# A change to a kernel

A Trainium2 kernel in Tile. Each change is traced through the code before it is run; then its result is given, and at the end why.

## The inputs

From the reference program:

~~~python
D_MODEL = 1024
BATCH = 1
SEQ = 512
DEPTH = 1
HEAD_DIM = 64
MEM_LEN = 256
GRID_W = 64
NA_HEADS = D_MODEL // (2 * HEAD_DIM)
NA_WIN_ROWS = 8
NA_WIN_COLS = 16
DIL_PAIRS = ((128, 1), (512, 4), (2048, 16))
DIL_GROUPS = len(DIL_PAIRS)
DIL_HEADS_PER_GROUP = D_MODEL // (4 * HEAD_DIM)
DIL_HEADS = DIL_GROUPS * DIL_HEADS_PER_GROUP
DIL_BLOCK = 128
MEM_HEADS = 4
T5_BUCKETS = 32
T5_MAX_DIST = 1024
N_GROUPS = 4
EXPERTS_PER_GROUP = 8
N_EXPERTS = N_GROUPS * EXPERTS_PER_GROUP
TOP_K = 2
D_EXPERT = D_MODEL // 2
MOE_BLOCK = 256
EPS = 1e-6
NEG_INF = -1e30
NA_W = NA_HEADS * HEAD_DIM
DIL_W = DIL_HEADS * HEAD_DIM
DIL_OUT_W = DIL_HEADS_PER_GROUP * HEAD_DIM
MEM_W = MEM_HEADS * HEAD_DIM
IN_COLS = 3 * NA_W + 3 * DIL_W + MEM_W
MIX_W = NA_W + DIL_OUT_W + MEM_W
IN_SPLITS = (NA_W, 2 * NA_W, 3 * NA_W, 3 * NA_W + DIL_W, 3 * NA_W + 2 * DIL_W, 3 * NA_W + 3 * DIL_W)
kernel_name = 'hybrid_natten_dilated_memory_hmoe_encoder'
_drawn_inputs = setup_inputs
def setup_inputs(seed: int = 0) -> dict:
    key = jax.random.key(seed)
    ks = jax.random.split(key, 18)
    f32 = jnp.float32
    def nrm(k, shape, sc):
        return jax.random.normal(k, shape, f32) * sc
    L = DEPTH
    return {
        'x': nrm(ks[0], (BATCH, SEQ, D_MODEL), 1.0),
        'mem': nrm(ks[1], (BATCH, MEM_LEN, D_MODEL), 1.0),
        'g_mix': 1.0 + nrm(ks[2], (L, D_MODEL), 0.02),
        'w_in': nrm(ks[3], (L, D_MODEL, IN_COLS), D_MODEL ** -0.5),
        'qk_gain': 1.0 + nrm(ks[4], (L, 3, 2, HEAD_DIM), 0.02),
        'na_rpb': nrm(ks[5], (L, NA_HEADS, 2 * NA_WIN_ROWS - 1, 2 * NA_WIN_COLS - 1), 0.1),
        't5_table': nrm(ks[6], (T5_BUCKETS, DIL_HEADS), 0.1),
        'g_mem': 1.0 + nrm(ks[7], (L, D_MODEL), 0.02),
        'w_mem_kv': nrm(ks[8], (L, D_MODEL, 2 * MEM_W), D_MODEL ** -0.5),
        'w_out': nrm(ks[9], (L, MIX_W, D_MODEL), MIX_W ** -0.5),
        'g_ffn': 1.0 + nrm(ks[10], (L, D_MODEL), 0.02),
        'w_r1': nrm(ks[11], (L, D_MODEL, N_GROUPS), D_MODEL ** -0.5),
        'b_r1': nrm(ks[12], (L, N_GROUPS), 0.01),
        'w_r2': nrm(ks[13], (L, D_MODEL, N_EXPERTS), D_MODEL ** -0.5),
        'b_r2': nrm(ks[14], (L, N_EXPERTS), 0.01),
        'w1': nrm(ks[15], (L, N_EXPERTS, D_MODEL, D_EXPERT), D_MODEL ** -0.5),
        'w3': nrm(ks[16], (L, N_EXPERTS, D_MODEL, D_EXPERT), D_MODEL ** -0.5),
        'w2': nrm(ks[17], (L, N_EXPERTS, D_EXPERT, D_MODEL), D_EXPERT ** -0.5),
    }
def setup_inputs(seed=0):
    import zlib
    import numpy as np
    out = dict(_drawn_inputs(seed))
    spreads = {}
    factors = {'g_mix': 3.76,
     'qk_gain': 4.464,
     'na_rpb': 2.933,
     't5_table': 3.163,
     'g_mem': 8.0,
     'b_r1': 23.648,
     'b_r2': 31.448,
     'g_ffn': 8.0}
    for name, (base, spread) in spreads.items():
        noise = np.random.default_rng([zlib.crc32(name.encode()), seed]).standard_normal(out[name].shape)
        drawn = base * np.exp(spread * noise) if base else spread * noise
        out[name] = jnp.asarray(drawn.astype(out[name].dtype))
    for name, factor in factors.items():
        out[name] = (out[name] * factor).astype(out[name].dtype)
    return out
~~~

## The kernel

This version passes the check below. Parts that the changes do not touch are left out, as marked.

~~~python
import math
from contextlib import ExitStack
import numpy as np
import concourse.bass as bass
import concourse.tile as tile
from concourse import mybir
from concourse.act_sets import SETS
from concourse.masks import make_identity
from concourse._compat import with_exitstack
F32 = mybir.dt.float32
F32R = mybir.dt.float32r
BF16 = mybir.dt.bfloat16
# ... lines 13 to 17 left out
PS = bass.MemoryType.PSUM
DR = bass.MemoryType.DRAM
P = 128
S = 512
D = 1024
KT = D // P
M = 256
NE = 32
NPAIR = 16
CAP = 64
FAR = 1024
# ... lines 29 to 35 stand in the diff
QA, KA, VA, QD, KD, VD, QM = 0, 512, 1024, 1536, 2304, 3072, 3840
@with_exitstack
def tile_encoder(ctx: ExitStack, tc, x, mem, g_mix, g_mem, g_ffk, w_in, w_kv, w_out, gains,
                 na_tab, dil_tab, w_r, b_r, w1, w3, w2, out):
    nc = tc.nc
    V = nc.vector
# ... lines 42 to 48 stand in the diff
        return cst.tile([P, 4, n], F32, name=name, tag="x", padded_shape=[P, 4, D])
    rk = ctx.enter_context(tc.tile_pool(name="rk", bufs=1))
    big = ctx.enter_context(tc.tile_pool(name="big", bufs=1))
    BUFS = {"q": 1, "g": 2, "h": 4, "b": 1, "m": 2, "k0": 1, "k1": 1, "k2": 1, "va": 1}
    x_sb = xtile("x_sb")
    gx = cst.tile([P, KT], F32, name="gx")
    gm = cst.tile([P, KT], F32, name="gm")
    gfk = cst.tile([P, 2, KT], F32, name="gfk")
    gn = cst.tile([P, 6], F32, name="gn")
# ... lines 58 to 63 left out
    ident = cst.tile([P, P], F32, name="ident")
    make_identity(nc, ident)
    keep = ExitStack()
    r1 = keep.enter_context(tc.tile_pool(name="r1", bufs=1))
    def granule(kind, name, dt=F32):
        return big.tile([P, 4, 512], dt, name=name, tag=kind, bufs=BUFS[kind])
# ... lines 70 to 72 left out
    for tag, n in (("kvm", 4), ("qTm", 4), ("dtmp", 2), ("vt", 2), ("vt", 2)):
        r3.tile([P, n * 256], F32, name="place", tag=tag, bufs=2 if tag == "vt" else 1)
    r2 = att_stack.enter_context(tc.tile_pool(name="r2", bufs=1, side="right"))
    for tag, n, bufs in (("sq", 256, 1), ("pr", 512, 4), ("dst", 96, 2), ("rst", 16, 2), ("nat", 32, 2), ("mrg", 48, 2),
                         ("al", 16, 1), ("acl", 16, 2), ("rw", 12, 5), ("st", 8, 6)):
        for _ in range(bufs):
            r2.tile([P, n], F32, name="place", tag=tag, bufs=bufs)
    wr = r2.tile([P, KT, 36], F32, name="wr")
    br = r2.tile([P, 36], F32, name="br")
    lg = r2.tile([P, 4, 36], F32, name="lgt")
    for tag, n, bufs in (("raw", 256, 4), ("pT", 512, 2)):
        for _ in range(bufs):
            r2.tile([P, n], F32, name="place", tag=tag, bufs=bufs)
# ... lines 86 to 105 left out
    def start(q):
        if q and q[0][0]():
            g = q.pop(0)[1]
            active.append(g)
# ... lines 110 to 116 left out
    def phase():
        for g in sorted(active, key=lambda g: urgency.get(g, 5)):
            advance(g)
    def join(g):
        active.append(g)
# ... lines 122 to 134 left out
    def rstd_ops(st):
        return [
            ("V", 0.07, lambda: V.tensor_scalar(st[:, 1], st[:, 0], 1.0 / D, EPS, op0=ALU.mult, op1=ALU.add)),
            ("A", 0.1, lambda: nc.scalar.activation(st[:, 2], st[:, 1], AF.Ln)),
            ("A", 0.1, lambda: nc.scalar.activation(st[:, 2], st[:, 2], AF.Exp, scale=-0.5)),
            ("V", 0.07, lambda: V.tensor_mul(st[:, 3], st[:, 2], st[:, 2])),
            ("V", 0.07, lambda: V.tensor_mul(st[:, 3], st[:, 3], st[:, 1])),
            ("V", 0.07, lambda: V.tensor_scalar(st[:, 3], st[:, 3], -0.5, 1.5, op0=ALU.mult, op1=ALU.add)),
            ("V", 0.07, lambda: V.tensor_mul(st[:, 3], st[:, 3], st[:, 2])),
        ]
    def rstd_end(st):
        for _, _, op in rstd_ops(st):
# ... lines 147 to 149 left out
    first_w = granule("q", "wq", F32R)
    for tag in [f"mix{a}{c}" for a in range(3) for c in "hl"] + [f"w{i}" for i in range(4, 2 * NW)] + ["mix3h", "mix3l"]:
        r1.tile([P, 512], F32R, name="place", tag=tag)
# ... lines 153 to 160 left out
    def halves(src, dst, eng=None):
        nc.scalar.activation(dst[0], src, AF.Copy)
# ... lines 163 to 165 left out
    class Group:
        def __init__(self, src, col, post, order="nat", steps=4, rows=None, dims=False):
            self.src, self.col, self.post, self.order, self.steps, self.dims = src, col, post, order, steps, dims
            self.left, self.rows = steps, hT if rows is None else rows
# ... lines 170 to 173 left out
        def load(self, parts=1):
            self.raw = granule("g", "wc").rearrange("p a (b c) -> p (a b) c", c=2 * P)
            src = self.src[:, self.col:self.col + 2 * P].rearrange("(k p) c -> p k c", p=P)
            for i in range(0, KT, KT // parts):
                ks = slice(i, i + KT // parts)
                nc.sync.dma_start(self.raw[:, ks], src[:, ks])
        def split(self, q, eng=None):
            s = self.raw[:, 2 * q:2 * q + 2]
            h, l = halves(s, pieces(2 * P), eng)
            for k in range(2):
                self.hi.append(h[:, k])
                self.lo.append(l[:, k])
        def tokens(self, a):
            if self.order == "rot":
                return [slice(a * P - 64, a * P + 64)] if a else [slice(0, 64), slice(S - 64, S)]
            return [slice(a * P, (a + 1) * P)]
        def products(self, a):
            if not self.dims:
                p = bank("pj", 2, "pj")
                for n, tok in enumerate(self.tokens(a)):
                    for k in range(KT):
                        amid.pop((a, k), lambda: None)()
                        th, tl = self.rows["h"][k][:, tok], self.rows["l"][k][:, tok]
# ... lines 197 to 199 left out
                        nc.tensor.matmul(o, tl, self.hi[k], start=False, stop=(k == KT - 1))
                return self.post(self, a, p)
            b, half = a // 2, a % 2
            if half == 0:
                self.p = bank("pj", 2, "pj")
            for k in range(4 * half, 4 * half + 4):
                h, l = self.hi[k][:, b * P:(b + 1) * P], self.lo[k][:, b * P:(b + 1) * P]
                th, tl = self.rows["h"][k], self.rows["l"][k]
                nc.tensor.matmul(self.p, h, th, start=(k == 0), stop=False)
                nc.tensor.matmul(self.p, h, tl, start=False, stop=False)
                nc.tensor.matmul(self.p, l, th, start=False, stop=(k == KT - 1))
            return self.post(self, b, self.p) if half else None
# ... lines 212 to 229 left out
    def qk_post(g, a, p, gi, order, rot, fac, dst):
# ... lines 231 to 237 left out
        nc.scalar.activation(raw.rearrange("p h d -> p (h d)"), p[:, 0:2 * P], AF.Copy)
# ... lines 239 to 241 left out
        V.tensor_scalar(w[:, 0], w[:, 0], rr(a), EPS, op0=ALU.mult, op1=ALU.add)
# ... lines 243 to 245 left out
        nc.scalar.activation(w[:, 1], w[:, 1], AF.Exp, scale=-0.5)
# ... lines 247 to 250 left out
        V.tensor_scalar(w[:, 2], w[:, 2], -0.5, 1.5, op0=ALU.mult, op1=ALU.add)
        V.scalar_tensor_tensor(w[:, 2], w[:, 2], r(a), w[:, 1], op0=ALU.mult, op1=ALU.mult)
        V.tensor_tensor(raw, raw, w[:, 2].unsqueeze(2).to_broadcast([P, 4, 64]), op=ALU.mult)
# ... lines 254 to 256 left out
        for hp in range(2):
            nc.tensor.transpose(q[:, hp * P:(hp + 1) * P], raw[:, 2 * hp:2 * hp + 2].rearrange("p h d -> p (h d)"), ident)
        yield 2
        for hp in range(2):
            for d, s in places(dst[:, hp], q[:, hp * P:(hp + 1) * P], a, order, rot):
                nc.scalar.activation(d, s, AF.Copy, scale=gn[:, gi:gi + 1])
        g.left -= 1
    def v_post(g, a, p, fac, dst):
        yield
        yield 1
        nc.scalar.activation(dst, p[:, 0:2 * P], AF.Copy, scale=fac(a))
        g.left -= 1
    def v_edge(g, p):
        yield
        yield 1
        nc.scalar.activation(box_v["d"][0:64, 0, 0:256], p[0:64, 0:256], AF.Copy, scale=fac[0:64, 0, 0, 0:1])
        nc.scalar.activation(box_v["e"][0:64], p[0:64, 256:512].rearrange("p (h d) -> p h d", h=2), AF.Copy,
                             scale=fac[0:64, 2, 0, 0:1])
        g.left -= 1
    def v_turn(g, b, p, order, fac, dst):
        yield
        yield 0
        vt = r3.tile([P, S], F32, name="vt", tag="vt", bufs=2)
        if order == "cls":
            nc.scalar.activation(vt.rearrange("p (j s) -> p s j", j=4), by_tok(p), AF.Copy)
        else:
            d, s = by_col(vt), by_row(p)
            nc.scalar.activation(d[:, :, 8:64], s[:, :, 0:56], AF.Copy)
            nc.scalar.activation(d[:, :, 0:8], s[:, :, 56:64], AF.Copy)
# ... lines 286 to 290 left out
        for i in range(4):
            nc.tensor.transpose(q[:, i * P:(i + 1) * P], vt[:, i * P:(i + 1) * P], ident)
        yield
        V.tensor_tensor(dst, q.rearrange("p (i c) -> p i c", c=P),
                        fac.unsqueeze(2).to_broadcast([P, 4, P]), op=ALU.mult)
        g.left -= 2
    def logits(qT, kT, q0, ks):
        lg = [bank(f"lg{j}", 1, f"lg{j}") for j in range(2)]
        for k0, n, c0 in ks:
            for j in range(2):
                nc.tensor.matmul(lg[j][:, c0:c0 + n], qT[j * 64:(j + 1) * 64, q0:q0 + P],
                                 kT[j * 64:(j + 1) * 64, k0:k0 + n], start=True, stop=True)
        return lg
    def softmax(lg, bias, lo, hi, pr, st, fill=True):
# ... lines 305 to 318 left out
    def transpose_p(pr, cs):
        q = pt("pT")
        for j in range(2):
            for n, (c, w) in enumerate(cs):
                o = (j * len(cs) + n) * P
                nc.tensor.transpose(q[:w, o:o + P], pr[:, j, c:c + w], ident)
# ... lines 325 to 349 left out
        return r2.tile([P, 2, 256], F32, name=name, tag="pr", bufs=NPR)
# ... lines 351 to 353 left out
    def mix_tiles(k):
        t = granule("m", "mixm", F32R)
        for i in range(2):
            mixh[k // 2 * 2 + i], mixl[k // 2 * 2 + i] = t[:, 2 * i], t[:, 2 * i + 1]
    def mix_store(k, src, a=None):
# ... lines 359 to 366 left out
        nc.scalar.activation(h, src, AF.Copy)
        V.tensor_sub(l, src, h)
    def unit(g, place, a, qT, kT, ks, bias, lo, hi, v, vready, after, last, then=None):
# ... lines 370 to 372 left out
        pr = ptile("pr")
# ... lines 374 to 392 left out
        place = slice(place * P, (place + 1) * P)
        pv(acc[:, place], sv, v, chunks(hi))
        yield
        after(acc, place)
        if last:
            turn[0] += 1
    dt = granule("b", "dt")
    qTd, kTd = {}, {}
    dil = {}
    def dil_unit(hp, g, i, left):
        yield from lg_wait(0, 1)
        if g == 0:
# ... lines 405 to 408 left out
            if hp == 0:
                if i == 0:
                    dil["p"] = granule("m", "dp0")
# ... lines 412 to 438 left out
    def dil_merge(hp, box):
# ... lines 440 to 448 left out
        for j in range(4):
            nc.tensor.transpose(q[0:8, j * P:(j + 1) * P], cl[:, j].rearrange("p g h w -> p (g h w)"), ident)
# ... lines 451 to 456 left out
        for i in range(4):
            nc.tensor.transpose(q[:, i * 8:(i + 1) * 8], row[:, i], ident[0:8, 0:8])
# ... lines 459 to 483 left out
        for i in range(4):
            nc.tensor.transpose(q[0:4, i * P:(i + 1) * P], al[:, i], ident)
# ... lines 486 to 491 left out
        for j in range(4):
            nc.tensor.transpose(q[:, j * 4:(j + 1) * 4], row2[:, j], ident[0:4, 0:4])
# ... lines 494 to 496 left out
        box.append((w, acl))
    def dil_pv(hp, g, i, box, turn_of, vready):
# ... lines 499 to 505 left out
        else:
            pr = dil[hp, 1, i]
            V.tensor_mul(pr, pr, acl[:, i].unsqueeze(3).to_broadcast([P, 2, 2, P]))
# ... lines 509 to 515 left out
        else:
            q = pt("pT")
            for n in range(4):
                nc.tensor.transpose(q[:, n * P:(n + 1) * P], pr[:, n // 2, n % 2], ident)
# ... lines 520 to 535 left out
        if i == 3 and g == 1:
            tmp = r3.tile([P, 512], F32, name="dtmp", tag="dtmp", bufs=1)
            nc.scalar.activation(by_tok(tmp).rearrange("p s j -> p j s"), acc.rearrange("p (j s) -> p j s", j=4), AF.Copy)
# ... lines 539 to 548 left out
    def qk_tile(base, key):
        kind = (base in (QA, KA), key)
        if kind not in qk_pairs:
            qk_pairs[kind] = granule(f"k{key}", "qk")
        i = 2 * (base in (KA, KD))
        return qk_pairs[kind][:, i:i + 2]
    hTg = {c: [granule("h", f"hT{c}{j}", F32R) for j in range(2)] for c in "hl"}
    hT = {c: [g[:, k, :] for g in hTg[c] for k in range(4)] for c in "hl"}
    mT2 = {c: [r1.tile([P, 2, M], F32R, name=f"mT{c}{q}", tag=f"mix{q}{c}") for q in range(4)] for c in "hl"}
    mT = {c: [mT2[c][k // 2][:, k % 2, :] for k in range(KT)] for c in "hl"}
# ... lines 559 to 562 left out
    def qk(base, gi, order, rot, dd, key):
        def post(g, a, p):
            if key not in dd:
                dd[key] = qk_tile(base, key)
                if base == QA:
# ... lines 568 to 570 left out
        return Group(w_in, base + key * 256, post)
# ... lines 572 to 578 left out
    def mem_q(g, a, p):
        if "q" not in mm:
            mm["q"] = r3.tile([P, 2, S], F32, name="qTm", tag="qTm")
        return qk_post(g, a, p, 4, "col", False, facs(0), mm["q"])
    def dil_v(w):
        def post(g, a, p):
            if "d" not in box_v:
                t = xtile("vd")
                box_v["d"], box_v["row"], box_v["e"] = t[:, :, 0:768], t[:, :, 768:768 + P], t[:, 0:2, 768 + P:D]
# ... lines 588 to 593 left out
    def na_v(n):
        def post(g, b, p):
            if "a" not in box_v:
                box_v["a"] = granule("va", "va")
# ... lines 598 to 602 left out
    km, vm = Group(w_kv, 0, mem_k, steps=2, rows=mT), Group(w_kv, M, mem_v, steps=2, rows=mT)
# ... lines 604 to 615 left out
    def dil_logits(hp, g):
        for i in range(4):
            soft_q.append((lambda: gk[2 * g].done and (g == 1 or hp == 0 or turn[0] > TM[1]), dil_unit(hp, g, i, left[hp])))
    def mem_unit(hp, a):
        yield from unit(TM[hp], a, a, mm["q"][:, hp], mm["kv"][:, 0, hp], [(0, M, 0)], None, 0, M,
                        lambda c, j: mm["kv"][:, 1, c, (2 * hp + j) * 64:(2 * hp + j + 1) * 64], lambda: vm.done,
                        lambda acc, place: mix_store(6 + hp, acc) if a == 3 else None, a == 3)
# ... lines 623 to 625 left out
    for hp in range(2):
        for a in range(4):
            soft_q.append((lambda: qm.done and km.done and room(), mem_unit(hp, a)))
    dil_logits(1, 0)
    for hp in range(2):
        dil_logits(hp, 1)
        out_q.append((lambda hp=hp: left[hp][0] == 0, dil_merge(hp, boxes[hp])))
        for g in (1, 0):
            for i in range(4):
                out_q.append((lambda hp=hp: bool(boxes[hp]),
# ... lines 636 to 638 left out
    def na_prefetch(n):
        if n < len(na_order) and n not in nab:
            hp, a = na_order[n]
            lo, hi = NA_KEYS[a]
            if not nab:
                box_v["b"] = rk.tile([P, 2, 2, 256], F32, name="nab", tag="G")
# ... lines 645 to 647 left out
    def na_unit(n, hp, a):
        lo, hi = NA_KEYS[a]
        ks = [(384, 128, 0), (0, 64, 128)] if a == 3 else [(128 * a + lo, hi - lo, lo)]
        def after(acc, place):
            mix_store(hp, acc[:, place], a)
            if hp == 3:
                done_last.append(a)
# ... lines 655 to 658 left out
    for n, (hp, a) in enumerate(na_order):
        soft_q.append((lambda hp=hp: ak[hp // 2].done and room(), na_unit(n, hp, a)))
    st = r2.tile([P, 4, 4], F32, name="rst", tag="rst", bufs=2)
    def rows_turn(a):
        q = [bank(f"lg{j}", 1, "rT") if a % 2 else pt("rT") for j in range(2)]
        for k in range(KT):
            nc.tensor.transpose(q[k // 4][:, k % 4 * P:(k % 4 + 1) * P], x_sb[:, a, k * P:(k + 1) * P], ident)
        return q
    def rows_split(a, q, *others):
        others = list(others) + [lambda: None] * 4
        ts = []
        for j in range(2):
            t = r2.tile([P, 2, 256], F32, name="rt", tag="pr", bufs=NPR).rearrange("p a (b c) -> p (a b) c", c=P)
            V.tensor_tensor(t, q[j].rearrange("p (b c) -> p b c", c=P), gx[:, 4 * j:4 * j + 4].unsqueeze(2).to_broadcast([P, 4, P]),
                            op=ALU.mult)
            ts.append(t)
        hl = [[hTg[p][j][:, :, a * P:(a + 1) * P] for p in "hl"] for j in range(2)]
        for j in range(2):
            nc.scalar.activation(hl[j][0], ts[j], AF.Copy)
# ... lines 678 to 681 left out
    def rows_squares(a):
        junk = r2.tile([P, D], BF16, name="junk", tag="pT", bufs=2)
        if a >= 2:
            V.tensor_tensor_reduce(junk, x_sb[:, a], x_sb[:, a], 1.0, 0.0, ALU.mult, ALU.add, st[:, 0, a:a + 1])
        else:
            nc.scalar.activation(junk, x_sb[:, a], AF.Square, accum_out=st[:, 0, a:a + 1])
    rdr = drp.tile([S], F32, name="rdr")
    def fac_now():
        V.tensor_copy(fac[:, 0, 0], rstd_end(st))
        factor(0)
        rows_ready.append(True)
    def rows_late():
# ... lines 694 to 708 left out
        for _ in range(4):
# ... lines 710 to 716 left out
    def factor(n):
        V.scalar_tensor_tensor(fac[:, n, 1], fac[:, n, 0], 1.0 / 64, fac[:, n, 0], op0=ALU.mult, op1=ALU.mult)
    mem_sb = granule("m", "mem_sb")
    ms = [[mem_sb[:, 2 * a + f] for f in range(2)] for a in range(2)]
    def mem_rows():
        for _ in range(3):
# ... lines 723 to 725 left out
        sm = r2.tile([P, 4, 4], F32, name="rst", tag="rst", bufs=2)
# ... lines 727 to 730 left out
        for k in range(0, KT, 2):
# ... lines 732 to 734 left out
            for j in range(2):
                for a in range(2):
                    nc.tensor.transpose(q[:, (2 * j + a) * P:(2 * j + a + 1) * P],
                                        ms[a][(k + j) // 4][:, (k + j) % 4 * P:((k + j) % 4 + 1) * P], ident)
            yield
            for j in range(2):
                s = q[:, j * M:(j + 1) * M]
                nc.scalar.activation(mT["h"][k + j], s, AF.Copy, scale=gm[:, k + j:k + j + 1])
                V.scalar_tensor_tensor(mT["l"][k + j], s, gm[:, k + j:k + j + 1], mT["h"][k + j], op0=ALU.mult, op1=ALU.subtract)
            if k == 2:
                V.tensor_add(sm[:, 0, 0:2], sm[:, 0, 0:2], sm[:, 0, 2:4])
                V.tensor_copy(fac[:, 4, 0, 0:2], rstd_end(sm[:, :, 0:2]))
                V.scalar_tensor_tensor(fac[:, 4, 1, 0:2], fac[:, 4, 0, 0:2], 1.0 / 64, fac[:, 4, 0, 0:2], op0=ALU.mult, op1=ALU.mult)
    def consts_late():
# ... lines 749 to 756 left out
        V.tensor_tensor(wr, wr, gfk[:, 1].unsqueeze(2).to_broadcast([P, KT, 36]), op=ALU.mult)
    def load_x(*rows, n=1):
        for a in rows:
            for c in range(0, D, D // n):
                nc.sync.dma_start(x_sb[:, a, c:c + D // n], x[a * P:(a + 1) * P, c:c + D // n])
    q = pt("warm")
    for k in range(14):
        nc.tensor.transpose(q[:, k % 4 * P:(k % 4 + 1) * P], ident, ident)
# ... lines 765 to 774 left out
    groups[0].split(0)
    def split_rest():
        groups[0].split(2, V)
        groups[0].split(3)
    rows_split(0, q, lambda: groups[0].split(1), *([lambda: None] * 2), split_rest)
# ... lines 780 to 788 left out
    def load_wo(n, hk):
        t = granule("g", "wo")
# ... lines 791 to 800 left out
    def load_w(count=1):
        for _ in range(count):
# ... lines 803 to 808 left out
            kind = RING[n % len(RING)]
            if kind in BUFS:
                t = granule(kind, f"w{w}_{e}_{q}")
            else:
                t = rings[kind].tile([P, 4, 512], F32, name=f"w{w}_{e}_{q}", tag="ring" + kind, bufs=RING.count(kind))
            wt[pr, w, q, h] = t
            if w == 1 and pr == NPAIR - 1 and q == 1:
                for k in (0, 2) if h else ():
                    for i in range(2):
                        nc.sync.dma_start(wt[pr, w, q, i][:, k:k + 2], w3[pr + 16 * i].rearrange("(p k) c -> p k c", k=KT)[:, 4 + k:6 + k, :])
            elif w < 2:
                nc.sync.dma_start(t, (w1, w3)[w][e].rearrange("(p k) c -> p k c", k=KT)[:, 4 * q:4 * q + 4, :])
# ... lines 821 to 837 left out
    for n, g in enumerate(groups):
        for a in range(g.steps):
            def products():
                post = g.products(a)
                if post:
                    active.append(post)
            def before():
# ... lines 845 to 847 left out
                for q in qs:
                    if g is groups[-1]:
                        wo_split(0, 4 + q)
                    else:
                        groups[n + 1].split(q)
                if a == g.steps - 1:
                    loads.pop(0)()
                if n == 5 and a == 0:
                    active.append(consts_late())
            step(products, before)
    for k in (2, 3, 0, 1):
        wo_big[k] = granule("h", "wob", F32R)
    def x_rows(dram, a, n=D):
        return bass.AP(tensor=dram.tensor, offset=dram.offset + 16 * a * D, ap=[[D, 16], [64 * D, 8], [1, n]])
# ... lines 862 to 868 left out
    x1 = xtile("x1")
    for a in range(4):
        nc.scalar.dma_start(x1[:, a], x_rows(x, a))
    def small(name, shape, dt=F32):
        return rk.tile(shape, dt, name=name)
    iota = small("iota", [P, P])
    pos1 = small("pos1", [P, 4])
    down = small("down", [P, 4])
    ones = small("ones", [P, P], BF16)
    upper = small("upper", [P, P], BF16)
    onef = small("onef", [P, 1])
    rst = small("rst", [P, 4, 4])
    sqs = small("sqs", [P, 4, 2])
    O = small("O", [P, 2, 4, NE], BF16)
    places_ = small("places", [P, P])
    eid = small("eid", [P, NE])
    half = small("half", [P, NE], BF16)
    mb = small("mb", [P, 4, NE], BF16)
    rank = small("rank", [P, 4, NE])
# ... lines 888 to 898 stand in the diff
    nc.gpsimd.iota(pos1, pattern=[[P, 4]], base=1, channel_multiplier=1, allow_small_or_imprecise_dtypes=True)
    nc.gpsimd.iota(down, pattern=[[-1, 4]], base=4, channel_multiplier=0, allow_small_or_imprecise_dtypes=True)
    nc.gpsimd.memset(ones, 1.0)
    nc.gpsimd.memset(onef, 1.0)
# ... lines 903 to 909 stand in the diff
            self.eng, self.dur, self.fn, self.deps, self.users = eng, dur, fn, [d for d in deps if d], []
            for d in self.deps:
                d.users.append(self)
            self.start, self.way = None, None
    tasks, block = [], [0]
    def task(eng, dur, fn, *deps):
        tasks.append(Task(eng, dur, fn, deps))
        return tasks[-1]
    def run_tasks():
        LAT = {"P": 0.15, "V": 0.13, "A": 0.2, "G": 0.15}
# ... lines 920 to 926 left out
        while left:
# ... lines 928 to 934 left out
            _, t, at = best
            t.start, end[t] = at, at + t.dur
            free[t.eng] = at + t.dur
            left.remove(t)
            order.append(t)
        for t in order:
            t.fn()
    wop_order = ((0, 1), (0, 0), (1, 1), (2, 1), (3, 1), (1, 0), (2, 0), (3, 0))
    NF = 3
# ... lines 944 to 950 stand in the diff
            V.tensor_add(sl, sl, p)
        def square(a, n):
            junk = r3.tile([P, 512], BF16, name="junk", tag="dtmp", bufs=1)
            nc.scalar.activation(junk, x1[:, a, n * 512:(n + 1) * 512], AF.Square, accum_out=sqs[:, a, n:n + 1])
        def rows(a):
            st = {}
            def turn_x(n):
                st["q", n] = bank("pt", NPT, "tTp")
                for k in range(4):
                    c = n * 512 + k * P
                    nc.tensor.transpose(st["q", n][:, k * P:(k + 1) * P], x1[:, a, c:c + P], ident)
            def copy(n):
                if "tT" not in st:
                    st["tT"] = r3.tile([P, 2, 512], F32, name="tT", tag=("qTm", "kvm")[a % 2])
                nc.scalar.activation(st["tT"][:, n], st["q", n], AF.Copy)
# ... lines 966 to 972 left out
            for n in (1, 0):
                t = task("P", 0.46, lambda n=n: turn_x(n), x_done.get((a, n)), *pt_free[-NPT:][:1] if len(pt_free) >= NPT else ())
                c = task("A", 0.57, lambda n=n: copy(n), t, rl_done.get(a - 2))
                pt_free.append(c)
                rl = task("P", 0.95, lambda n=n: logits_x(n), c, rl, *free_lg.get(a - 2, ()))
            rl_done[a] = rl
            s = rst[:, :, a:a + 1]
            r = s[:, 3]
            w = [task("V", 0.07, lambda: V.tensor_add(s[:, 0], sqs[:, a, 0:1], sqs[:, a, 1:2]), sq_done.get((a, 0)), sq_done.get((a, 1)))]
            for eng, dur, f in rstd_ops(s):
# ... lines 983 to 997 stand in the diff
            def temp(*shape):
                n = used[0]
                used[0] += math.prod(shape)
                s = slice(n, used[0])
                return lambda: st["scr"][:, s].rearrange("p (k e) -> p k e", k=shape[0]) if len(shape) == 2 else st["scr"][:, s]
            d4, bias, ge, mm, d, fm, ps_, ix = temp(4), temp(4), temp(4), temp(16), temp(NE), temp(NE), temp(2), temp(2)
            C, Cg, best, where = temp(2, 16), temp(2, 16), temp(8), temp(8)
            G4, FL, o, g = lg[:, a, 0:4], lg[:, a, 4:36], O[:, :, a], gt[:, :, a]
            def m(i):
                return mm()[:, i:i + 1]
            def v(dur, fn, *deps):
                return task("V", dur, fn, *deps)
# ... lines 1010 to 1013 left out
            t = v(0.15, lambda: V.scalar_tensor_tensor(d4(), G4, m(0), down, op0=ALU.is_equal, op1=ALU.mult), t0)
            t = v(0.1, lambda: V.tensor_reduce(m(1), d4(), axis=AX.X, op=ALU.max), t)
            t = v(0.07, lambda: V.tensor_scalar(bias(), d4(), m(1), NEG, op0=ALU.not_equal, op1=ALU.mult), t)
            t = v(0.11, lambda: V.tensor_tensor(fm().rearrange("p (g e) -> p g e", g=4), FL.rearrange("p (g e) -> p g e", g=4),
                                                bias().unsqueeze(2).to_broadcast([P, 4, 8]), op=ALU.add), t)
# ... lines 1019 to 1022 left out
            def rank_mm():
                st["q"] = bank(f"lg{a % 2}", 1, "rk")[:, 0:NE]
                nc.tensor.matmul(st["q"], ones, half, start=True, stop=False)
# ... lines 1026 to 1029 left out
            rk_ = task("P", 0.15, rank_mm, lgt, o0, o1, *[mb_done[b] for b in range(a)])
            mb_done[a] = v(0.1, lambda: V.tensor_add(mb[:, a], o[:, 0], o[:, 1]), o0, o1)
            t = v(0.14, lambda: V.tensor_mul(d(), mb[:, a], st["q"]), mb_done[a], rk_)
            t = v(0.1, lambda: V.tensor_add(at[:, a:a + 1], d()[:, 0:1], d()[:, 16:17]), t)
            def slots():
                if not Gs:
                    Gs.append(G_tile())
                V.tensor_scalar(Gs[0][:, a], places_, at[:, a:a + 1], None, op0=ALU.is_equal)
            G_last.append(v(0.2, slots, t))
            ge_ = v(0.07, lambda: V.tensor_scalar(ge(), G4, m(0), None, op0=ALU.subtract), t0)
            ge_ = task("A", 0.2, lambda: nc.scalar.activation(ge(), ge(), AF.Exp, accum_out=m(8)), ge_)
            e_ = v(0.07, lambda: V.tensor_sub(m(6), best()[:, 1:2], best()[:, 0:1]), best_)
            e_ = task("A", 0.1, lambda: nc.scalar.activation(m(6), m(6), AF.Exp), e_)
            g0 = v(0.1, lambda: V.tensor_scalar(g[:, 0:1], m(6), 1.0, m(8), op0=ALU.add, op1=ALU.mult), e_, ge_)
            g0 = v(0.07, lambda: V.reciprocal(g[:, 0:1], g[:, 0:1]), g0)
            g1 = v(0.07, lambda: V.tensor_mul(g[:, 1:2], g[:, 0:1], m(6)), g0)
            E, eng, slow = (V, "V", 1) if a in ON_DVE else (nc.gpsimd, "G", 2)
            def e(dur, fn, *deps):
                return task(eng, dur * slow, fn, *deps)
            c_ = e(0.1, lambda: E.tensor_add(C(), o[:, :, 0:16], o[:, :, 16:32]), o0, o1)
            def v0():
                t = (r3, r2)[a // 2].tile([P, S], F32R, name="val", tag=("vt", "pT")[a // 2], bufs=2)
                st["A"], st["v"] = t[:, 0:256].rearrange("p (k s) -> p k s", k=2), t[:, 256:352].rearrange("p (k v e) -> p k v e", k=2, v=3)
                E.tensor_scalar(st["v"][:, :, 0], C(), pos1[:, a:a + 1], None, op0=ALU.mult)
            v_ = e(0.17, v0, c_)
            vg = e(0.1, lambda: E.tensor_mul(Cg(), C(), g.unsqueeze(2).to_broadcast([P, 2, 16])), c_, g1)
            v1 = e(0.08, lambda: E.tensor_copy(st["v"][:, :, 1], Cg()), vg, v_)
            v2 = e(0.1, lambda: E.tensor_sub(st["v"][:, :, 2], Cg(), st["v"][:, :, 1]), v1)
            rc = task("A", 0.2, lambda: nc.scalar.activation(rank[:, a], st["q"], AF.Copy), rk_)
            t = [v(0.11, lambda k=k: V.tensor_tensor_reduce((d, fm)[k](), o[:, k], st["q"], 1.0, 0.0, ALU.mult, ALU.add, ps_()[:, k:k + 1]), rk_, t)
                 for k in range(2)]
            free_lg[a] = (*t, rc)
            A_ = [e(0.24, lambda k=k: E.tensor_scalar(st["A"][:, k], places_, ps_()[:, k:k + 1], None, op0=ALU.is_equal), t[k], v_) for k in range(2)]
            def first_gather():
# ... lines 1064 to 1072 stand in the diff
                for k in range(2):
                    nc.tensor.matmul(tb[0][:, 0:48], st["A"][:, k], st["v"][:, k].rearrange("p v e -> p (v e)"),
                                     start=(a == 0 and k == 0), stop=(a == 3 and k == 1))
            tb_done[a] = task("P", 0.1, table, A_[1], A_[0], v2, tb_done.get(a - 1))
        for a, n in LISTED:
            block[0] = a
            def mm(a=a, n=n):
                wo_products(a, n, (0, 1, 2, 3))
                parts[a, n] = pos[n]
            p = task("P", 2.75, mm, *wop_prev[-2:-1], *last_p)
            last_p[:] = [p]
            x_done[a, n] = task("V", 0.67, lambda a=a, n=n: add_x(a, n, parts[a, n]), p)
            wop_prev.append(x_done[a, n])
            sq_done[a, n] = task("A", 0.8, lambda a=a, n=n: square(a, n), x_done[a, n])
        G_last = []
# ... lines 1088 to 1093 stand in the diff
    tab = small("tab", [P, 32])
    slot = small("slot", [P, 4, 16])
    gate = small("gate", [P, 16])
    tb = [None]
    def wo_post(a, n, p, last):
        yield 6
        sl = x1[:, a, n * 512:(n + 1) * 512]
        V.tensor_add(sl, sl, p)
        if last:
# ... lines 1103 to 1137 left out
    until(lambda: not active)
    assert not soft_q and not out_q
    route()
    keep.close()
    moe = ExitStack()
    ring_ = moe.enter_context(tc.tile_pool(name="ringd", bufs=1, reuse_waits="tile"))
    for kind in "dejk":
        rings[kind] = ring_
        ring_.tile([P, 4, 512], F32, name="place", tag="ring" + kind)
# ... lines 1147 to 1155 stand in the diff
        xT = wk_.tile([P, 4, P], F32, name="xT", tag="xT", bufs=4)
        V.tensor_tensor(xT, q, gfk[:, 0, 4 * half:4 * half + 4].unsqueeze(2).to_broadcast([P, 4, P]), op=ALU.mult)
        return xT
    xT = [scale_x(first_x[0].rearrange("p (k s) -> p k s", k=4), 0)]
    none = small("none", [P, 16])
    V.tensor_scalar(none, tb[0][:, 0:16], 0.0, 4096.0, op0=ALU.is_equal, op1=ALU.mult)
# ... lines 1162 to 1173 stand in the diff
        rows_load(pr)
    for a in range(4):
        V.tensor_scalar(slot[:, a], tb[0][:, 0:16], float(a * P), None, op0=ALU.subtract)
    V.tensor_copy(tab, tb[0][:, 16:48])
    V.tensor_add(gate, tab[:, 0:16], tab[:, 16:32])
    ps_stack.close()
    ps2 = moe.enter_context(tc.tile_pool(name="ps2", bufs=1, space=PS, reuse_waits="tile"))
    def trp(name):
        return ps2.tile([P, 4, P], F32, name=name, tag="ct", bufs=5)
    def one_hot(pr):
        ot = ots[:, pr % 2]
        V.tensor_tensor(ot, iota.unsqueeze(1).to_broadcast([P, 4, P]), slot[:, :, pr:pr + 1].to_broadcast([P, 4, P]), op=ALU.is_equal)
        return ot
    def turn_rows(pr, halves=range(2)):
        nxt = []
# ... lines 1189 to 1196 stand in the diff
        return ps2.tile([P, F], F32, name=f"h{w}", tag="hy", bufs=3)
    def up_half(pr, w, q, p):
        for k in range(4 * q, 4 * q + 4):
            for h in range(2):
                nc.tensor.matmul(p[h * 64:(h + 1) * 64, :], xT[k // 4][:, k % 4, h * 64:(h + 1) * 64], wt[pr, w, q, h][:, k % 4, :],
                                 start=(k == 0), stop=(k == KT - 1), skip_group_check=True)
            if k % 4 == 3:
                load_w(2)
    def up(pr, w):
# ... lines 1206 to 1209 left out
    def combine(pr, c0, n, ot, yh, yl):
        def chunks():
            for a in range(4):
# ... lines 1213 to 1215 left out
                sl = x1[:, a, c0:c0 + n]
                V.tensor_add(sl, sl, c)
        return chunks
    ovi = small("ovi", [1, 1], I32)
    ovp = small("ovp", [P, 1])
    def leftover():
        wkb = wk_.tile([P, 2, 4, NE], F32, name="wkb", tag="uT", bufs=1, padded_shape=[P, 4, 4, NE])
        for h in range(2):
            V.tensor_scalar(rank[:, :, 16 * h:16 * h + 16], rank[:, :, 16 * h:16 * h + 16], float(CAP + h * FAR), None, op0=ALU.is_gt)
        V.tensor_mul(wkb, O, rank.unsqueeze(1).to_broadcast([P, 2, 4, NE]))
        V.tensor_mul(wkb, wkb, gt.unsqueeze(3).to_broadcast([P, 2, 4, NE]))
# ... lines 1227 to 1236 left out
    p_first = []
    def gate_half(pr):
        if pr:
            p1 = up(pr, 0)
        else:
            p1 = up_tile(0)
            p_first.append(up_tile(1))
            up_half(0, 0, 0, p1)
            up_half(0, 1, 0, p_first[0])
# ... lines 1246 to 1252 stand in the diff
        while pr == NPAIR - 1 and between:
            between.pop(0)()
        if pr:
            p3 = up(pr, 1)
# ... lines 1257 to 1263 stand in the diff
        for f in range(4):
            nc.tensor.transpose(t[:, f, :], u[:, f::4], ident)
        uT = wk_.tile([P, 4, P], F32, name="uT", tag="uT", bufs=1)
        nc.scalar.activation(uT, t, AF.Copy)
        while between:
            between.pop(0)()
        return uT
    def expert_out(pr, uT):
        ot = one_hot(pr)
        ys = [ps2.tile([P, 512], F32, name="y", tag="hy", bufs=3) for _ in range(2)]
        for q in range(2):
            for n, y in enumerate(ys):
                for f in range(2 * q, 2 * q + 2):
                    for h in range(2):
                        nc.tensor.matmul(y[h * 64:(h + 1) * 64, :], uT[:, f, h * 64:(h + 1) * 64],
                                         rows_of(wt[pr, 2, q, h])[:, f % 2, n * 512:(n + 1) * 512],
                                         start=(f == 0), stop=(f == 3), skip_group_check=True)
                if q:
                    yh, yl = [wk_.tile([P, 512], F32R, name="y" + c, tag="y" + c, bufs=2) for c in "hl"]
                    nc.scalar.activation(yh, y, AF.Copy, scale=gate[:, pr:pr + 1])
                    V.scalar_tensor_tensor(yl, y, gate[:, pr:pr + 1], yh, op0=ALU.mult, op1=ALU.subtract)
                    between.append(combine(pr, n * 512, 512, ot, yh, yl))
            load_w(2)
    def last_out(pr, uT):
        ot = one_hot(pr)
        yt, y2 = {}, {}
        def products(c0, n, fs):
            if c0 not in yt:
                yt[c0] = ps2.tile([P, 512], F32, name="y", tag="hy", bufs=3)[:, 0:n]
            for f in fs:
                for h in range(2):
                    nc.tensor.matmul(yt[c0][h * 64:(h + 1) * 64, :], uT[:, f, h * 64:(h + 1) * 64],
                                     wt[pr, 2, c0 // 512, h][:, f, c0 % 512:c0 % 512 + n],
                                     start=(f == 0), stop=(f == 3), skip_group_check=True)
        def gated(c0, n):
            yh, yl = [wk_.tile([P, 512], F32R, name="y" + c, tag="xT" if c0 else "y" + c, bufs=4 if c0 else 2)[:, 0:n] for c in "hl"]
            nc.scalar.activation(yh, yt[c0], AF.Copy, scale=gate[:, pr:pr + 1])
            V.scalar_tensor_tensor(yl, yt[c0], gate[:, pr:pr + 1], yh, op0=ALU.mult, op1=ALU.subtract)
# ... lines 1302 to 1305 left out
        def store(c, c0, a):
            sl = x1[:, a, c0:c0 + 512]
            V.tensor_add(sl, sl, c)
            (nc.sync, nc.scalar)[a % 2 if c0 else 0].dma_start(x_rows(out[:, c0:c0 + 512], a, 512), sl)
        def first(*blocks):
            for a in blocks:
                c = ps2.tile([P, 512], F32, name="c", tag="ct", bufs=5)
                spread_out(c, 0, 512, a)
                store(c, 0, a)
# ... lines 1315 to 1324 left out
        for c0 in (512, 768):
            for a in range(4):
                spread_out(cs[a][:, c0 - 512:c0 - 256], c0, 256, a)
                if c0 == 768:
                    store(cs[a], 512, a)
    for pr in range(NPAIR - 1):
        uT = hidden(pr, gate_half(pr))
        expert_out(pr, uT)
# ... lines 1333 to 1339 left out
    flag = nc.values_load(ovi[0:1, 0:1], min_val=0, max_val=2 * S)
    with tc.If(flag > 0):
        with tc.tile_pool(name="ov", bufs=1) as ov, tc.tile_pool(name="ovps", bufs=1, space=PS) as ovs:
            with tc.For_i(0, NE) as e:
                ws = []
                for w, (src, kk) in enumerate(((w1, KT), (w3, KT), (w2, 4))):
                    t = ov.tile([P, kk, KT * 512 // kk], F32, name=f"ow{w}")
                    nc.sync.dma_start(t, src[bass.ds(e, 1)].rearrange("o (p k) c -> p (o k) c", k=kk) if w < 2
                                      else src[bass.ds(e, 1)].rearrange("o (k p) c -> p (o k) c", p=P))
                    ws.append(t)
# ... lines 1350 to 1363 stand in the diff
                        p = ovs.tile([P, F], F32, name=f"ovh{w}")
                        for k in range(KT):
                            nc.tensor.matmul(p, tT[:, k], ws[w][:, k], start=(k == 0), stop=(k == KT - 1))
                        hp.append(p)
                    u = ov.tile([P, F], F32, name="ovu")
                    nc.scalar.activation(u, hp[0], AF.Silu)
                    V.tensor_mul(u, u, hp[1])
                    uT = ov.tile([P, 4, P], F32, name="ovuT")
                    for f in range(4):
                        q = ovs.tile([P, P], F32, name="ovq1")
                        nc.tensor.transpose(q, u[:, f * P:(f + 1) * P], ident)
                        V.tensor_copy(uT[:, f], q)
                    for n in range(2):
                        y = ovs.tile([P, 512], F32, name="ovy")
                        for f in range(4):
                            nc.tensor.matmul(y, uT[:, f], ws[2][:, f, n * 512:(n + 1) * 512], start=(f == 0), stop=(f == 3))
                        V.scalar_tensor_tensor(o[:, n * 512:(n + 1) * 512], y, gv, o[:, n * 512:(n + 1) * 512],
                                               op0=ALU.mult, op1=ALU.add)
                    nc.sync.dma_start(x_rows(out, a), o)
def _tables(na_rpb, t5_table):
# ... lines 1384 to 1386 left out
    rp = np.concatenate([na_rpb.reshape(8, 15 * 31), np.full((8, 1), neg, np.float32)], axis=1)
    parts = []
    for a, kc0, nk in ((0, 0, 23), (1, 8, 31), (3, 40, 24)):
# ... lines 1390 to 1395 left out
        parts.append(np.where(ok, ix, 465))
# ... lines 1397 to 1402 left out
    tp = np.concatenate([t5_table, np.full((1, 12), neg, np.float32)], axis=0)
# ... lines 1404 to 1411 left out
def _layout(inp):
# ... lines 1413 to 1415 left out
    d = {
        "x": a["x"][0], "mem": a["mem"][0],
        "g_mix": a["g_mix"][0].reshape(KT, P).T, "g_mem": a["g_mem"][0].reshape(KT, P).T, "g_ffk": np.stack([a["g_ffn"][0].reshape(P, KT), a["g_ffn"][0].reshape(KT, P).T], axis=1),
# ... lines 1419 to 1425 left out
def kernel(**inputs):
# ... lines 1427 to 1432 left out
    for name, v in lay.items():
        arrays[f"in_{name}_dram"] = v
        args.append(nc.dram_tensor(f"in_{name}_dram", v.shape, mybir.dt.from_np(v.dtype), kind="ExternalInput").ap())
    args.append(nc.dram_tensor("out_0_dram", (S, D), F32, kind="ExternalOutput").ap())
# ... lines 1437 to 1439 left out
    return r.results[0]["out_0_dram"].reshape(1, S, D)
~~~

## The check

Each version is built for the chip and then run in the instruction-level simulator with its race detector on. The run must end, and the outputs must be finite and agree with the reference within bounds. A version can fail by a data race, a semaphore race, a deadlock, NaN or inf, wrong values, a read of memory that it has not written, or a refusal by the build. The simulator fills memory that was never written with NaN and refuses most reads of bytes that still belong to an earlier tile. Tile gives a tile its slot at its first write; tiles of one tag take their slots in the order in which the code first writes them, while other ready work may be reordered; a deadlock over slots is found when the kernel is built. The race detector takes semaphore waits and drains, with what follows from them, as order. Queue order serves between TensorE's matmuls and transposes, except in the row-tile case below; on another engine it does not order a compute instruction's write after an earlier compute instruction's read, whatever the distance. It also counts as data races, when nothing orders them, two engines on one PSUM bank and 32-partition quadrant, reads included; two matmuls from different row tiles of one tiling mode into one bank and quadrant; and two Pool instructions in which different Q7 cores both read or both write the same 16 partitions, the cores being counted from each operand's start partition. A wait on an engine's compute instruction covers its earlier compute instructions. Most reads of SBUF or PSUM bytes last written under another tensor's name are refused, padding included.

## Change 1, to the kernel above

~~~diff
--- before.py
+++ after.py
@@ -29,7 +29,8 @@
 F = 512
 EPS = 1e-6
 NEG = -1e30
-RING = "w b q k2 k1 h h g g v f m m h h d e j k k0 va".split()
+XW = 1032
+RING = "w b q k2 k1 h h g g k0 va v f m m h h d e j k".split()
 LN_EXP = [s.name for s in SETS].index("natural_log_exp_and_others")
 NA_KEYS = ((64, 248), (0, 248), (0, 248), (0, 192))
 NA_COL = (0, 184, 184, 432)
@@ -42,7 +43,7 @@
     cst = ctx.enter_context(tc.tile_pool(name="cst", bufs=1))
     drp = ctx.enter_context(tc.tile_pool(name="drp", bufs=1, space=DR))
     gov = drp.tile([S, NE], F32, name="gov")
-    xd = drp.tile([S, D], F32, name="xd")
+    xd = drp.tile([S, D + 1], F32, name="xd")
     man = ExitStack()
     man.enter_context(tc.manual_schedule())
     def xtile(name, n=D):
@@ -888,11 +889,7 @@
     gt = small("gt", [P, 2, 4])
     at = small("at", [P, 4])
     nc.gpsimd.iota(iota, pattern=[[1, P]], base=1, channel_multiplier=0, allow_small_or_imprecise_dtypes=True)
-    spread = places_.rearrange("p (h b o j i) -> p h o b j i", h=2, b=2, o=2, j=8)
-    for h in range(2):
-        for o in range(2):
-            nc.gpsimd.iota(spread[:, h, o], pattern=[[16, 2], [1, 8], [(32, -32)[o], 2]], base=1 + h * FAR + o * 40, channel_multiplier=0,
-                           allow_small_or_imprecise_dtypes=True)
+    nc.gpsimd.iota(places_, pattern=[[FAR, 2], [1, CAP]], base=1, channel_multiplier=0, allow_small_or_imprecise_dtypes=True)
     nc.gpsimd.iota(eid, pattern=[[1, NE]], base=0, channel_multiplier=0, allow_small_or_imprecise_dtypes=True)
     nc.gpsimd.memset(half[:, 0:16], 0.0)
     nc.gpsimd.memset(half[:, 16:32], FAR / P)
@@ -903,7 +900,7 @@
     V.tensor_scalar(upper, iota, pos1[:, 0:1], None, op0=ALU.is_ge)
     def G_tile():
         return rk.tile([P, 4, P], F32, name="G", tag="G", padded_shape=[P, 8, P])
-    xr, xr2, Gs, first_x = [], [], [], []
+    Gs, first_x = [], []
     class Task:
         def __init__(self, eng, dur, fn, deps):
             self.block = block[0]
@@ -944,7 +941,7 @@
     FIRST, LISTED = wop_order[:NF], wop_order[NF:]
     LEAD = 1.0
     def route():
-        x_done, sq_done, lgt_done, free_lg, tb_done, pt_free, rl_done, mb_done, wop_prev, f_done = {}, {}, {}, {}, {}, [], {}, {}, [], {}
+        x_done, sq_done, lgt_done, free_lg, tb_done, pt_free, rl_done, mb_done, wop_prev, r_dones = {}, {}, {}, {}, {}, [], {}, {}, [], []
         parts, last_p, x_got = {}, [], {}
         def add_x(a, n, p):
             sl = x1[:, a, n * 512:(n + 1) * 512]
@@ -983,15 +980,10 @@
                 w.append(task(eng, dur, f, w[-1]))
             r_done = w[-1]
             lgt = task("V", 0.17, lambda: V.scalar_tensor_tensor(lg[:, a], st["l"][:, 0:36], r, br, op0=ALU.mult, op1=ALU.add), rl, r_done)
-            def full():
-                if a % 2 == 0:
-                    xr2.append(granule(("k0", "va")[a // 2], "xr"))
-                xr.append(xr2[a // 2][:, 2 * (a % 2):2 * (a % 2) + 2].rearrange("p a b -> p (a b)"))
-                nc.scalar.activation(xr[a], x1[:, a], AF.Copy, scale=r)
             def store():
-                nc.gpsimd.dma_start(xd[a * P:(a + 1) * P], xr[a])
-            f_done[a] = task("A", 1.1, full, r_done, f_done.get(a - 1))
-            task("G", 1.0, store, f_done[a])
+                nc.gpsimd.dma_start(xd[a * P:(a + 1) * P, 0:D], x1[:, a])
+            task("G", 1.0, store, x_done.get((a, 0)), x_done.get((a, 1)))
+            r_dones.append(r_done)
             choose(a, lgt)
         def choose(a, lgt):
             st, used = {}, [0]
@@ -1064,9 +1056,9 @@
                 if a == 0:
                     first_x.append(bank("pj", 2, "xq"))
                 for k in range(4):
-                    nc.tensor.matmul(first_x[0][:, k * P:(k + 1) * P], xr[a][:, k::KT], Gs[0][:, a],
+                    nc.tensor.matmul(first_x[0][:, k * P:(k + 1) * P], x1[:, a, k::KT], Gs[0][:, a],
                                      start=(a == 0 and k == 0), stop=(a == 3), skip_group_check=True)
-            x_got[a] = task("P", 0.9, first_gather, G_last[-1], f_done[a], x_got.get(a - 1), last_p[0], x_done[LISTED[-2]])
+            x_got[a] = task("P", 0.9, first_gather, G_last[-1], x_done.get((a, 0)), x_done.get((a, 1)), x_got.get(a - 1), last_p[0], x_done[LISTED[-2]])
             def table():
                 if a == 0:
                     tb[0] = bank("pv", 1, "tb")
@@ -1088,6 +1080,7 @@
         for a in range(4):
             block[0] = a
             rows(a)
+        task("G", 1.0, lambda: nc.gpsimd.dma_start(xd.rearrange("(a p) c -> p a c", p=P)[:, :, D:D + 1], rst[:, 3].unsqueeze(2)), *r_dones)
         task("P", 3.0, lambda: None, x_got[3])
         run_tasks()
     ON_DVE = (3,)
@@ -1147,9 +1140,9 @@
     att_stack.close()
     wk_ = moe.enter_context(tc.tile_pool(name="wk", bufs=1, side="right", reuse_waits="tile"))
     rings["v"] = rings["f"] = wk_
-    for tag, n, bufs in (("u", 2, 1), ("ringf", 8, 1), ("ringv", 8, 1), ("xT", 2, 4), ("rows", 4, 2), ("uT", 2, 1)):
+    for tag, n, bufs in (("u", 2, 1), ("ringf", 8, 1), ("ringv", 8, 1), ("xT", 2, 4), ("rows", XW / 256, 2), ("uT", 2, 1)):
         for _ in range(bufs):
-            wk_.tile([P, n * 256], F32, name="place", tag=tag, bufs=bufs)
+            wk_.tile([P, int(n * 256)], F32, name="place", tag=tag, bufs=bufs)
     load_w(12)
     ots = rk.tile([P, 2, 4, P], F32R, name="ot", tag="G")
     def scale_x(q, half):
@@ -1162,12 +1155,13 @@
     V.scalar_tensor_tensor(none, tb[0][:, 0:16], -1.0, none, op0=ALU.add, op1=ALU.add)
     where_ = small("where", [P, 16], U32)
     V.tensor_copy(where_, none)
-    rows_in = [wk_.tile([P, D], F32, name="rows", tag="rows", bufs=2) for _ in range(2)][::-1]
+    rows_in = [wk_.tile([P, XW], F32, name="rows", tag="rows", bufs=2) for _ in range(2)][::-1]
+    rs = small("rs", [P, 2])
     def rows_load(pr):
         if pr < 2:
             nc.gpsimd.memset(rows_in[pr], 0.0)
         if pr < NPAIR:
-            nc.gpsimd.indirect_dma_start(out=rows_in[pr % 2], out_offset=None, in_=xd,
+            nc.gpsimd.indirect_dma_start(out=rows_in[pr % 2][:, 0:D + 1], out_offset=None, in_=xd,
                                          in_offset=bass.IndirectOffsetOnAxis(ap=where_[:, pr:pr + 1], axis=0),
                                          bounds_check=S - 1, oob_is_err=False)
     for pr in range(2):
@@ -1189,8 +1183,9 @@
         for half in halves:
             q = trp("xTp")
             for k in range(4):
-                nc.tensor.transpose(q[:, k], rows_in[pr % 2][:, 4 * half + k::KT], ident)
+                nc.tensor.transpose(q[:, k], rows_in[pr % 2][:, 4 * half + k:D:KT], ident)
             nxt.append(scale_x(q, half))
+        nc.scalar.activation(rs[:, pr % 2:pr % 2 + 1], rows_in[pr % 2][:, D:D + 1], AF.Copy)
         rows_load(pr + 2)
         return nxt
     def up_tile(w):
@@ -1246,7 +1241,7 @@
             xT.extend(turn_rows(0, (1,)))
             up_half(0, 0, 1, p1)
         u = wk_.tile([P, F], F32, name="u", tag="u", bufs=1)
-        nc.scalar.activation(u, p1, AF.Silu)
+        nc.scalar.activation(u, p1, AF.Silu, scale=rs[:, pr % 2:pr % 2 + 1])
         return u
     def hidden(pr, u):
         nonlocal xT
@@ -1257,7 +1252,7 @@
         else:
             p3 = p_first[0]
             up_half(0, 1, 1, p3)
-        V.tensor_mul(u, u, p3)
+        V.scalar_tensor_tensor(u, p3, rs[:, pr % 2:pr % 2 + 1], u, op0=ALU.mult, op1=ALU.mult)
         if pr + 1 < NPAIR:
             xT = turn_rows(pr + 1)
         t = trp("uTp")
@@ -1350,14 +1345,15 @@
                 for a in range(4):
                     gv = ov.tile([P, 1], F32, name="gv")
                     nc.sync.dma_start(gv, gov[a * P:(a + 1) * P, bass.ds(e, 1)])
-                    t = ov.tile([P, D], F32, name="ovt")
-                    nc.sync.dma_start(t, xd[a * P:(a + 1) * P])
+                    t = ov.tile([P, D + 1], F32, name="ovt")
+                    nc.sync.dma_start(t, xd[a * P:(a + 1) * P, 0:D + 1])
+                    V.tensor_scalar_mul(t[:, 0:D], t[:, 0:D], t[:, D:D + 1])
                     o = ov.tile([P, D], F32, name="ovo")
                     nc.sync.dma_start(o, x_rows(out, a))
                     tT = ov.tile([P, KT, P], F32, name="ovtT")
                     for k in range(KT):
                         q = ovs.tile([P, P], F32, name="ovq1")
-                        nc.tensor.transpose(q, t[:, k::KT], ident)
+                        nc.tensor.transpose(q, t[:, k:D:KT], ident)
                         V.tensor_scalar_mul(tT[:, k], q, gfk[:, 0, k:k + 1])
                     hp = []
                     for w in range(2):
~~~

### Trace

1. Hunks in order.
- `XW = 1032` is new. `RING` keeps its 21 entries, with "k0 va" moved from positions 19, 20 to 9, 10.
- `xd` (DRAM) grows to `[S, D + 1]`.
- `places_`: four interleaved iotas become one, `[[FAR, 2], [1, CAP]]`.
- `xr`, `xr2`, `f_done` and `full()` go; `r_dones` comes. `store` copies `x1[:, a]` unscaled to `xd[.., 0:D]`.
- `first_gather` takes `x1[:, a, k::KT]` as its stationary operand, into the "pj" bank.
- A new GpSimd DMA writes `rst[:, 3]` to column `D` of `xd`.
- Tag "rows" grows from 1024 to 1032 columns; `rs` `[P, 2]` is new in `rk`.
- The gather writes `[:, 0:D + 1]`; `turn_rows` slices `k:D:KT` and copies column `D` into `rs`.
- `Silu` gets `scale=rs`; `tensor_mul(u, u, p3)` becomes `scalar_tensor_tensor` with `rs`.
- The overflow branch loads 1025 columns and scales by the last.

2. Is the arithmetic kept? Before, rows were `r * x1`, transposed, scaled by `gfk`, multiplied by w1 and w3. Now `p1` and `p3` lack `r`. Their partitions are slots: `p[h * 64:(h + 1) * 64, :]` takes its partitions from the columns of `xT`, which are the partitions of `rows_in`. So a per-partition `rs` fits. `Silu(rs * p1)` and `(p3 * rs) * u` give the old values. Empty slots hold 0 from the memset for pairs 0 and 1, and finite older rows later, as the old rows did; `one_hot` selects no token for them.

3. Is `rs` written before its first read? Pair 0, in `gate_half`: `xT.extend(turn_rows(0, (1,)))` writes `rs[:, 0]`, then `Silu` reads it. `hidden(0)` reads `rs[:, 0]` on VectorE, then `turn_rows(1)` writes `rs[:, 1]`. Pair 1 reads column 1 twice, then `turn_rows(2)` rewrites column 0, whose readers were traced earlier. Pair 7 reads column 1, written in `hidden(6)`. Pair 15 reads column 1, written by `turn_rows(15)` in `hidden(14)`; lines 1333 to 1339 for that pair are left out. In each trip the copy is traced before `rows_load(pr + 2)` refills the buffer, so Tile orders the gather after that read. Both accesses are on named tiles, so the waits are generated.

4. Does the first half of pair 0 match its `rs`? `first_x` is `x1[:, a, k::KT]` transposed times `Gs[0][:, a]`, whose columns follow `places_`. `A` is built from the same `places_`, and through `tb` gives `where_`, hence the partitions of `rows_in[0]`. Slot order is therefore the same in both. The slice `k::KT` of 1024 columns has 128 elements. In `rows_in`, `4 * half + k:D:KT` gives 128 for k = 0 (0 to 1016) and for index 7 (7 to 1023); the bound `D` keeps column 1024 out.

5. Is the new `places_` right? The pattern gives 2 × 64 = 128 values: 1 to 64 on columns 0 to 63, and 1025 to 1088 on columns 64 to 127. The old iotas: h = 0, o = 0 covers 1–8, 17–24, 33–40, 49–56; o = 1 with base 41 covers 41–48, 57–64, 9–16, 25–32. That is the same set, with h outermost in both. Only the slot order within each expert changes. The `half` offset is 128 × `FAR / P` = 1024, which agrees. One Pool instruction over all 128 partitions remains, with the `iota` and `eid` tiles as neighbours, each starting at partition 0.

6. Do token numbers agree in `xd`? `pos1` is `a * 128 + p + 1` and `where_` subtracts 1. The store puts `x1[p, a]` in row `a * 128 + p`. The new DMA views `xd` as "(a p) c -> p a c", so `rst[p, 3, a]` lands in row `a * 128 + p`, column 1024. `r = s[:, 3]` with `s = rst[:, :, a:a + 1]` is that element. All four are written in `rows(a)`, and `r_dones` places the DMA after them. All 1025 columns of all 512 rows are written before the gather is traced.

7. Is that DMA legal? The destination is `[128, 4, 1]` with steps 1025, 131200 and 1. The source is `[128, 4, 1]`, with the partition in dim 0 only. The Trainium skill, page "DMA: Bandwidth & Descriptors", says such short runs cost one descriptor per element, and gives that as slow rather than refused. That is 512 pairs, 32 per engine over 16 engines. The slice is kept as a unit last dimension on both sides (`D:D + 1`, `unsqueeze(2)`), with no cast and no element named twice. Whether the builder objects to single-element runs, the Trainium skill does not say. The column is disjoint from the bytes of the four stores.

8. Does `store` see finished rows? `x1[:, a]` is complete after both `add_x`. For `LISTED` pieces `x_done` is a task dependency. For `FIRST` = (0,1), (0,0), (1,1), `x_done.get` may give `None`, and the add is in `wo_post`, finished by `until(lambda: not active)` before `route()`. Block 0 is all `FIRST`; block 1 waits for (1,0); blocks 2 and 3 wait for both halves. `first_gather` carries the same two dependencies.

9. Later writers of `x1`: `combine`, and `store` in `last_out`, do `V.tensor_add(sl, sl, c)`. The store DMAs and gather matmuls now read `x1` directly and are traced inside `route()`, earlier, so Tile adds write-after-read waits. They also follow from data: `combine` depends on `rows_in`, which depends on the stores completing.

10. Operands. The matmul has F32 `x1` from SBUF and F32 `Gs`, as `xr` was F32. `scalar_tensor_tensor` has one PSUM tensor `p3`, SBUF `u`, and an SBUF pointer, all starting at partition 0; the page "PSUM — Partial Sum Buffer" allows one PSUM tensor input. ScalarE reads `p1` and VectorE reads `p3`, separate "hy" tiles. The gather row is 4100 bytes on both sides, into a tile of 4128.

11. Can the ring reorder deadlock? `full()` held the one-slot tags "k0" and "va" for `xr` until `first_gather`. With it gone, the previous tiles are the attention q/k pair and `va`, whose readers end with attention. Weight n = 9 and 10 now take them, then n = 30, 31, one ring length later. Each load waits only on matmuls of weights 21 places earlier. `rings["v"]` and "f" move to 11 and 12, and are first needed later than before; `wk_` exists by `load_w(12)`. The count of loads issued before that, in lines 1103 to 1137, is left out. The counts of "h", "g", "m" are unchanged.

12. Space: "rows" grows 32 bytes per buffer, 64 in all; `rs` adds 8 bytes plus padding; `ovt` adds 4 plus padding. The total cannot be formed from the printed pools. In the overflow branch `t[:, 0:D]` is scaled in place by its column `D`, then sliced `k:D:KT`, which restores the old rows.

13. No fault follows from the printed lines. The riskiest new access is the read of `rs[:, 0]` by the first `Silu`, which depends on column 1024 of `xd`; it is closed by the `r_dones` DMA in `route()` and the copy in `turn_rows(0, (1,))`. The remaining risks are a build refusal of the single-element DMA or lack of space. The forecast is a pass.

Verdict before the run: it passes the check (chance of passing: 66 in 100).

### Result

The version passed the check. It also gave the right result on a Trainium2 chip.

## Why change 1 passed

A near version produced NaN or inf:

~~~text
NonfiniteError: xd_61 has 406 nan elements, 0.6782945736434108% of the runs that the gather moves
~~~

From that version to this one:

~~~diff
--- before.py
+++ after.py
@@ -44,5 +44,5 @@
     drp = ctx.enter_context(tc.tile_pool(name="drp", bufs=1, space=DR))
     gov = drp.tile([S, NE], F32, name="gov")
-    xd = drp.tile([S, XW], F32, name="xd")
+    xd = drp.tile([S, D + 1], F32, name="xd")
     man = ExitStack()
     man.enter_context(tc.manual_schedule())
@@ -890,9 +890,5 @@
     at = small("at", [P, 4])
     nc.gpsimd.iota(iota, pattern=[[1, P]], base=1, channel_multiplier=0, allow_small_or_imprecise_dtypes=True)
-    spread = places_.rearrange("p (h b o j i) -> p h o b j i", h=2, b=2, o=2, j=8)
-    for h in range(2):
-        for o in range(2):
-            nc.gpsimd.iota(spread[:, h, o], pattern=[[16, 2], [1, 8], [(32, -32)[o], 2]], base=1 + h * FAR + o * 40, channel_multiplier=0,
-                           allow_small_or_imprecise_dtypes=True)
+    nc.gpsimd.iota(places_, pattern=[[FAR, 2], [1, CAP]], base=1, channel_multiplier=0, allow_small_or_imprecise_dtypes=True)
     nc.gpsimd.iota(eid, pattern=[[1, NE]], base=0, channel_multiplier=0, allow_small_or_imprecise_dtypes=True)
     nc.gpsimd.memset(half[:, 0:16], 0.0)
@@ -1166,5 +1162,5 @@
             nc.gpsimd.memset(rows_in[pr], 0.0)
         if pr < NPAIR:
-            nc.gpsimd.indirect_dma_start(out=rows_in[pr % 2], out_offset=None, in_=xd,
+            nc.gpsimd.indirect_dma_start(out=rows_in[pr % 2][:, 0:D + 1], out_offset=None, in_=xd,
                                          in_offset=bass.IndirectOffsetOnAxis(ap=where_[:, pr:pr + 1], axis=0),
                                          bounds_check=S - 1, oob_is_err=False)
~~~

The most fragile place is the width of `xd` against what the indirect gather moves. `store` writes `xd[a * P:(a + 1) * P, 0:D]` and the new GpSimd DMA writes column `D:D + 1`, so 1025 columns per row have a writer. The gather reads whole rows, `in_=xd`. `drp.tile([S, D + 1], ...)` with `out=rows_in[pr % 2][:, 0:D + 1]` limits it to those 1025.

The near version declared `xd` as `[S, XW]` and gathered into all of `rows_in[pr % 2]`, 1032 columns. Columns 1025 to 1031 had no writer. The `places_` hunk between the two versions changes only the order of slots within an expert, so it does not bear on which columns of `xd` are written. The message fits: 7 / 1032 = 0.67829%, and 406 = 58 × 7 out of 58 × 1032 = 59856 elements. That is 58 rows, likely the filled slots of one pair's gather; the message does not name the pair.

The rule comes from the check and the message: memory never written holds NaN, and the run stops when the gather moves it, used later or not. Before the change, `xd` was `[S, D]` and `store` wrote every column.

`turn_rows` reads only `4 * half + k:D:KT` and `D:D + 1`, so the seven columns would likely not reach the output on a chip; no chip run of the near version is shown.

The trace in hindsight. Step 6 decided it: 1025 columns of 512 rows written before the gather, with step 10's 4100-byte row. Step 13 ranked the `rs` read as riskiest instead.

Step 11 is false in "Each load waits only on matmuls of weights 21 places earlier": loads n = 0 to 20 have no such predecessor; n = 9 and 10 follow the attention tiles of "k0" and "va". Its "until `first_gather`" is also incomplete: the old `store` DMAs read `xr` too, so they held those slots as well.

Steps 3 (pair 15), 8 (`wo_post` for `FIRST`) and 11 (load counts) rested on left-out lines; step 12 formed no total. The result settles the single-element DMA, the space and the ring order. No run shows that the `tc.If(flag > 0)` branch was taken, so step 12's overflow check stays open.

To carry over. When a DRAM scratch tensor gains a column and an indirect DMA gathers whole rows from it, compare the declared row width and the gather's destination slice with the columns that have a writer. Keep padding such as `XW` on the SBUF tile, outside the gathered slice.
